# A change to a kernel

A Trainium2 kernel in raw Bass. Each change is traced through the code before it is run; then its result is given, and at the end why.

## The inputs

From the reference program:

~~~python
D_MODEL = 1024
BATCH = 1
SEQ = 512
DEPTH = 1
CHUNK = 64
MIX_WIDTH = D_MODEL
A_HEADS = 8
A_KV_HEADS = 2
A_HEAD_DIM = 64
A_WIDTH = A_HEADS * A_HEAD_DIM
WINDOW = 128
WINDOW_CHUNKS = max(1, round(WINDOW / CHUNK))
B_HEADS = 4
B_KEY_DIM = 128
B_VAL_DIM = 128
B_WIDTH = B_HEADS * B_VAL_DIM
ROPE_BASE = 10000.0
GN_EPS = 1e-5
REL_BUCKETS = 32
REL_MAX_DIST = 128
N_GROUPS = 4
EXPERTS_PER_GROUP = 4
N_EXPERTS = N_GROUPS * EXPERTS_PER_GROUP
TOP_K_IN_GROUP = 2
D_EXPERT = 512
RMS_EPS = 1e-6
IN_SPLITS = [A_WIDTH, A_KV_HEADS * A_HEAD_DIM, A_KV_HEADS * A_HEAD_DIM,
             B_HEADS * B_KEY_DIM, B_HEADS * B_KEY_DIM, B_WIDTH, B_WIDTH]
IN_COLS = sum(IN_SPLITS)
kernel_name = "hymba_swa_sink_retention_hier_moe"
_drawn_inputs = setup_inputs
def setup_inputs(seed: int = 0) -> dict:
    key = jax.random.key(seed)
    ks = jax.random.split(key, 17)
    f = jnp.float32
    nrm = lambda k, shape, s: jax.random.normal(k, shape, f) * s
    return {
        "x": nrm(ks[0], (BATCH, SEQ, D_MODEL), 1.0),
        "norm1_g": 1.0 + nrm(ks[1], (DEPTH, D_MODEL), 0.01),
        "w_in": nrm(ks[2], (DEPTH, D_MODEL, IN_COLS), D_MODEL ** -0.5),
        "attn_sinks": nrm(ks[3], (DEPTH, A_HEADS), 0.5),
        "rel_bias": nrm(ks[4], (REL_BUCKETS, A_HEADS), 0.5),
        "ret_gn_g": 1.0 + nrm(ks[5], (DEPTH, B_WIDTH), 0.01),
        "w_out": nrm(ks[6], (DEPTH, MIX_WIDTH, D_MODEL), MIX_WIDTH ** -0.5),
        "norm2_g": 1.0 + nrm(ks[7], (DEPTH, D_MODEL), 0.01),
        "router_group_w": nrm(ks[8], (DEPTH, D_MODEL, N_GROUPS), D_MODEL ** -0.5),
        "router_group_b": nrm(ks[9], (DEPTH, N_GROUPS), 0.01),
        "router_expert_w": nrm(ks[10], (DEPTH, D_MODEL, N_EXPERTS), D_MODEL ** -0.5),
        "router_expert_b": nrm(ks[11], (DEPTH, N_EXPERTS), 0.01),
        "w_gate": nrm(ks[12], (DEPTH, N_EXPERTS, D_MODEL, D_EXPERT), D_MODEL ** -0.5),
        "w_up": nrm(ks[13], (DEPTH, N_EXPERTS, D_MODEL, D_EXPERT), D_MODEL ** -0.5),
        "w_down": nrm(ks[14], (DEPTH, N_EXPERTS, D_EXPERT, D_MODEL), D_EXPERT ** -0.5),
        "final_norm_g": 1.0 + nrm(ks[15], (D_MODEL,), 0.01),
    }
def setup_inputs(seed=0):
    import zlib
    import numpy as np
    out = dict(_drawn_inputs(seed))
    spreads = {}
    factors = {'norm1_g': 3.044,
     'attn_sinks': 64.0,
     'ret_gn_g': 5.344,
     'norm2_g': 4.455,
     'router_group_b': 36.768,
     'router_expert_b': 16.765,
     'final_norm_g': 32.846}
    for name, (base, spread) in spreads.items():
        noise = np.random.default_rng([zlib.crc32(name.encode()), seed]).standard_normal(out[name].shape)
        drawn = base * np.exp(spread * noise) if base else spread * noise
        out[name] = __import__('jax').numpy.asarray(drawn.astype(out[name].dtype))
    for name, factor in factors.items():
        out[name] = (out[name] * factor).astype(out[name].dtype)
    return out
~~~

## The kernel

This version passes the check below. Parts that the changes do not touch are left out, as marked.

~~~python
from contextlib import ExitStack
import math
import numpy as np
import concourse.bass as bass
from concourse import mybir
P = 128
ALU = mybir.AluOpType
ACT = mybir.ActivationFunctionType
F32 = mybir.dt.float32
F32R = mybir.dt.float32r
I32 = mybir.dt.int32
BF16 = mybir.dt.bfloat16
AX_X = mybir.AxisListType.X
D = 1024
S = 512
T = S // P
KD = D // P
# ... lines 18 to 21 left out
E = N_GROUPS * PER_GROUP
# ... lines 23 to 30 left out
GRAN = 2048
SEG = 512
NA, NB, NO = 3, 8, 4
N1 = NA + NB + NO
RING1, RING2, SPLIT = 4, 12, 3
# ... lines 36 to 42 stand in the diff
C_UPPER, C_COS, C_DECAY, C_BUCKET, C_END = 340, 468, 980, 2004, 2324
O_QA, O_KA, O_VA = 8192, 10240, 10752
# ... lines 45 to 49 left out
O_GAIN = 26624
# ... lines 51 to 82 left out
def used_value(g):
    return tile_value(g, T - 1) if g < N1 else 4 * N1 + (g - N1 + 1)
# ... lines 85 to 88 left out
def build(nc, x, norm1_g, w_in, attn_sinks, rel_bias, ret_gn_g, w_out, norm2_g, rg_w, rg_b, re_w, re_b,
          w_gate, w_up, w_down, final_g, table, out):
    ctx = ExitStack()
    with ctx:
        cursor = [(nc.sbuf_base + 63) // 64 * 64]
        def sb(name, width, dt=F32):
            t = nc.alloc_sbuf_tensor_at(name, [P, width], dt, offset=cursor[0])
            start = cursor[0]
            cursor[0] += (width * 4 + 31) // 32 * 32
            return t, start
        def sem(name):
            return ctx.enter_context(nc.semaphore(name))
        def dram(name, shape, dt):
            return nc.dram_tensor(name, shape, dt, kind="Internal").ap()
        hi_ring, _ = sb("hi_ring", SPLIT * GRAN, F32R)
        lo_ring, _ = sb("lo_ring", SPLIT * GRAN, F32R)
        act_hi, at_hi = sb("act_hi", 4096, F32R)
        act_lo, at_lo = sb("act_lo", 4096, F32R)
        res, _ = sb("res", T * D)
# ... lines 108 to 114 stand in the diff
        meta_out, _ = sb("meta_out", T * 2 * 4, I32)
        slot_idx, _ = sb("slot_idx", 2 * T, I32)
# ... lines 117 to 123 stand in the diff
        silu_g = nc.alloc_sbuf_tensor_at("silu_g", [P, F], F32, offset=at_hi + 3584 * 4)
        hid = nc.alloc_sbuf_tensor_at("hid", [P, F], F32, offset=at_lo + 3584 * 4)
        ps = ctx.enter_context(nc.psum_tensor("ps", [P, 8, 512], F32))
        def region(o, n):
            return arena[:, o:o + n]
        ident = keep[:, C_IDENT:C_IDENT + P]
# ... lines 130 to 161 left out
        gain_cols = over[:, T * N_LOGITS:T * N_LOGITS + 2 * KD].bitcast(F32)
        gain1_col, gain2_col = gain_cols[:, 0:KD], gain_cols[:, KD:2 * KD]
        h2_buf = [region(O_XG, D), region(O_XG + D, D)]
        gain2 = region(O_GAIN, D)
# ... lines 166 to 171 stand in the diff
        tokens = stat[:, 24:24 + 2 * T]
# ... lines 173 to 178 stand in the diff
        joined = [region(10 * GRAN + i * D, D) for i in range(2)]
        res_t = res[:, :].rearrange("p (t d) -> p t d", t=T)
        ht_hi = act_hi[:, :].rearrange("p (k s) -> p k s", k=KD)
        ht_lo = act_lo[:, :].rearrange("p (k s) -> p k s", k=KD)
        xt = [(act_hi[:, b * D:(b + 1) * D].rearrange("p (k s) -> p k s", k=KD),
# ... lines 184 to 198 left out
        records = act_lo[:, 3584:4096].rearrange("p (t k e f) -> p k t e f", t=T, k=2, f=4)
        bn_raw = norm_tmp[:, 0:T * 6].rearrange("p (t c) -> p t c", t=T)
        bn_mv = norm_tmp[:, 24:24 + T * 2].rearrange("p (t c) -> p t c", t=T)
        gn_r = norm_tmp[:, 32:32 + T]
# ... lines 203 to 208 stand in the diff
        out_v = out.rearrange("b (t p) d -> t p (b d)", p=P)
# ... lines 210 to 217 stand in the diff
        rw_scaled = sem("rw_scaled")
        sinks_in, cos_in, rel_in, bias_in = sem("sinks_in"), sem("cos_in"), sem("rel_in"), sem("bias_in")
        gain_rows_in, gains_turned, gains_set = sem("gain_rows_in"), sem("gains_turned"), sem("gains_set")
        gain_in, keep_in, ident_in = sem("gain_in"), sem("keep_in"), sem("ident_in")
        w1_in = [sem(f"w1_in{s}") for s in range(RING1)]
        w2_in = [sem(f"w2_in{s}") for s in range(RING2)]
        hi_done, lo_done, mm_done = sem("hi_done"), sem("lo_done"), sem("mm_done")
# ... lines 225 to 245 left out
        sent_set, sent_out, meta_set, meta_sent = (
            sem(n) for n in ("sent_set", "sent_out", "meta_set", "meta_sent"))
# ... lines 248 to 253 stand in the diff
        down_ready = sem("down_ready")
        y_in = [sem(f"y_in{t}") for t in range(T)]
# ... lines 256 to 260 left out
        idx_ready, x3_ready, pool_passed = sem("idx_ready"), sem("x3_ready"), sem("pool_passed")
        unit_passed = sem("unit_passed")
        over_set, ov_w, ov_info, ov_rows, ov_sent, ov_pe, ov_act, ov_dve = (
            sem(n) for n in ("over_set", "ov_w", "ov_info", "ov_rows", "ov_sent", "ov_pe", "ov_act", "ov_dve"))
# ... lines 265 to 267 left out
        def long_lists(eng, unit, first=None, after=None, otherwise=None):
            eng.wait_ge(over_set, 1)
            total = eng.value_load(over[0:1, 2 * UNITS:2 * UNITS + 1], min_val=0, max_val=UNITS)
            with eng.If(total > 0):
# ... lines 272 to 275 left out
                with eng.Fori(0, S // P - 1) as r:
                    with eng.Fori(0, E) as e:
                        flag = eng.value_load(over[0:1, bass.ds(r * E + e, 1)], min_val=0, max_val=1)
                        with eng.If(flag > 0):
# ... lines 280 to 282 left out
                            eng.sem_inc(unit_passed, 1)
# ... lines 284 to 288 left out
        def raw(slot):
            return arena[:, slot * GRAN:(slot + 1) * GRAN]
# ... lines 291 to 308 left out
        def as_chunks(ap, n=SEG):
            return ap.rearrange("p (k n) -> p k n", n=n)
        block = ctx.enter_context(nc.Block())
        @block.sync
        def _(sp):
            def load_x(t):
                sp.dma_start(res_t[:, t, :], x_v[t]).then_inc(x_in[t], 16)
            def load1(g):
                if g >= RING1:
                    sp.wait_ge(lo_done, split_value(g - RING1))
# ... lines 319 to 343 left out
                sp.dma_start(dst, src).then_inc(w1_in[slot1(g)], 16)
            load_x(0)
            sp.dma_start(ident, table[:, C_IDENT:C_IDENT + P]).then_inc(ident_in, 16)
# ... lines 347 to 351 left out
            sp.dma_start(keep[:, P:C_KEEP], table[:, P:C_KEEP]).then_inc(keep_in, 16)
            for g in range(2, N1):
                load1(g)
            def load_expert(kind, e, half, slot):
                w = {"g": w_gate_v, "u": w_up_v}
# ... lines 357 to 363 stand in the diff
                return (-1, 0, 1, 0, 1, 2)[s // 2]
            for n in range(RING2):
                kind, e = ("g", 0) if n < 2 else (kind_of(n), expert_shift(n))
                if n < RING1:
                    sp.wait_ge(lo_done, split_value(N1 - RING1 + (n - N1) % RING1))
                elif n == RING1:
                    sp.wait_ge(m_turned, T)
                    sp.wait_ge(m_lo, T)
                elif n == O_P // GRAN:
                    sp.wait_ge(lg_ready, 2 * T)
                if n == RING2 - 4:
                    sp.wait_ge(rows_in[0], 16)
                if n in (RING1 + 1, RING1 + 3):
                    sp.wait_ge(h2_out[(n - RING1) // 2], 16)
                load_expert(kind, e, n % 2, n)
            with sp.Fori(1, E // 2 - 1) as q:
                for s in range(RING2):
                    sp.wait_ge(lo_done, q * RING2 + (split_value(N1 + s + RING2) - 2 * RING2))
                    load_expert(kind_of(s), q * 2 + expert_shift(s), s % 2, s)
            for s in range(RING2):
                sp.wait_ge(lo_done, split_value(N1 + N2 - 2 * RING2 + s))
                if s < 6:
                    load_expert(kind_of(s), E - 2 + expert_shift(s), s % 2, s)
                else:
                    kind, e = (("u", E - 1), ("d", E - 2), ("d", E - 1))[(s - 6) // 2]
                    load_expert(kind, e, s % 2, s)
# ... lines 390 to 397 stand in the diff
                for t in range(T):
                    for k in range(2):
                        sp.dma_start(raw(t)[:, k * D:(k + 1) * D],
                                     y_dram[k * S + t * P:k * S + (t + 1) * P, :]).then_inc(y_in[t], 16)
            long_lists(sp, load_unit, after=load_rows)
            for t in range(T):
                sp.wait_ge(o_final, t + 1)
                sp.dma_start(out_v[t], res_t[:, t, :]).then_inc(out_sent, 16)
            sp.wait_ge(out_sent, 16 * T)
        @block.gpsimd
        def _(pool):
            for i, g in enumerate((norm1_g, norm2_g)):
                pool.dma_start(gain_rows[KD * i:KD * (i + 1), :], bass.AP(g.tensor, 0, [[P, KD], [1, P]])).then_inc(gain_rows_in, 16)
            pool.dma_start(bucket[0:REL_BUCKETS, :], table[0:REL_BUCKETS, C_BUCKET:C_END]).then_inc(rel_in, 16)
            pool.dma_start(rel_w[0:REL_BUCKETS, :], rel_bias).then_inc(rel_in, 16)
            nc.gpsimd.memset(sentinel, NO_ROW).then_inc(sent_set, 1)
            nc.gpsimd.iota(meta_rec[:, :, :, 0], [[P, T], [0, 2]], base=0, channel_multiplier=1).then_inc(meta_set, 1)
            nc.gpsimd.iota(meta_rec[:, :, :, 1], [[P, T], [S, 2]], base=0, channel_multiplier=1).then_inc(meta_set, 1)
# ... lines 416 to 422 left out
            pool.dma_start(sinks[:, :], bass.AP(attn_sinks.tensor, 0, [[0, P], [1, 8]])).then_inc(sinks_in, 16)
# ... lines 424 to 426 left out
            pool.dma_start(gn_g, bass.AP(ret_gn_g.tensor, 0, [[0, P], [1, 512]])).then_inc(cos_in, 16)
            pool.wait_ge(rel_out, 16)
            pool.dma_start(skew_dram, bass.AP(rel_dram.tensor, 0, [[0, P], [1, A_HEADS * REL_LEN]])).then_inc(skew_out, 16)
# ... lines 430 to 433 left out
            pool.dma_start(rbias[:, 0:N_GROUPS], bass.AP(rg_b.tensor, 0, [[0, P], [1, N_GROUPS]])).then_inc(rbias_in, 16)
            pool.dma_start(rbias[:, N_GROUPS:], bass.AP(re_b.tensor, 0, [[0, P], [1, E]])).then_inc(rbias_in, 16)
# ... lines 436 to 442 left out
            pool.dma_start(gain2, bass.AP(norm2_g.tensor, 0, [[0, P], [1, D]])).then_inc(gain_in, 16)
            def index_records(i, t0, t1):
                pool.wait_ge(hot_ready, i)
                for f in range(2):
                    nc.gpsimd.tensor_tensor(records[:, :, t0:t1, :, f], pair_tiles[:, :, t0:t1, :],
                                            index_tiles[:, :, t0:t1, f:f + 1].to_broadcast([P, 2, t1 - t0, E]),
                                            ALU.mult).then_inc(index_ready, 1)
            for t in range(T - 1):
                pool.wait_ge(h2_ready, t + 1)
                pool.dma_start(h2_dram[t * P:(t + 1) * P, :], h2_buf[t % 2]).then_inc(h2_out[t % 2], 16)
            index_records(1, 0, EARLY)
            pool.wait_ge(h2_ready, T)
# ... lines 455 to 467 stand in the diff
                with pool.If(more > 1):
                    with pool.If(more > 2):
                        move(P)
                    with pool.Else():
                        move(3 * QUARTER)
                with pool.Else():
                    with pool.If(more > 0):
                        move(2 * QUARTER)
# ... lines 476 to 487 stand in the diff
                    y[0:n, :], None, bounds_check=last_row, oob_is_err=False).then_inc(y_sent[b], 16))
            def scatter(b, e):
                pool.wait_ge(y_scaled, e * 2 + 2)
                pool.sem_inc(pool_passed, 1)
# ... lines 492 to 499 stand in the diff
                nc.gpsimd.tensor_copy(row_info[:, 4 * b:4 * b + 3], meta[:, bass.ds(e * 4, 3)]).then_inc(info_ready, 1)
                pool.wait_ge(info_ready, e + 1)
                if not last:
                    scatter(b, e)
            pool.wait_ge(x_turned, 2)
            pool.wait_ge(rows_in[0], 16)
# ... lines 506 to 509 left out
            with pool.Fori(1, E // 2 - 2) as q:
                for b in range(2):
# ... lines 512 to 517 stand in the diff
                pool.wait_ge(ov_info, c * 16 + 16)
                pool.sem_inc(pool_passed, 1)
                pool.indirect_dma_start(x_rows[0], None, h2_dram, bass.IndirectOffsetOnAxis(ap=ov_row[:, 0:1], axis=0),
                                        bounds_check=last_token, oob_is_err=False).then_inc(ov_rows, 16)
                pool.wait_ge(ov_act, c * 4 + 4)
                pool.sem_inc(pool_passed, 1)
# ... lines 524 to 526 left out
            def write_records():
                pool.wait_ge(last_joined, 2)
                pool.sem_inc(pool_passed, 1)
# ... lines 530 to 540 left out
            def add_slabs():
                for b in range(2):
                    pool.wait_ge(y_sent[b], 16 * (E // 2 - 1))
                for k in range(2):
                    for t in range(T):
                        if k:
                            pool.wait_ge(y_in[t], 16)
                        pool.dma_start(res_t[:, t, :], y_dram[k * S + t * P:k * S + (t + 1) * P, :],
                                       accum_op=ALU.add).then_inc(y_in[t], 16)
            long_lists(pool, traffic_unit, first=write_records, otherwise=add_slabs)
        @block.scalar
        def _(act):
            def split_piece(g, piece):
                if piece == 0:
                    if g < N1:
                        act.wait_ge(w1_in[slot1(g)], w1_value(g))
                    else:
                        act.wait_ge(w2_in[g - N1], 16)
                    if g >= SPLIT:
                        act.wait_ge(mm_done, used_value(g - SPLIT))
                if g == 0 and piece == 0:
                    act.wait_ge(gains_set, 1)
                src, dst, _ = piece_views(g, piece)
# ... lines 564 to 661 left out
            for g, t in STEPS:
# ... lines 663 to 676 left out
                if g in VG_LAST:
                    pair = VG_LAST.index(g)
                    act.wait_ge(mm_done, tile_value(g, t))
# ... lines 680 to 723 left out
            nc.scalar.activation(stat[:, 47:48], eps[:, 0:1], ACT.Silu)
            def split(n, n12, uses):
# ... lines 726 to 747 stand in the diff
                                             ACT.Copy).then_inc(hid_hi, 1)
                    if c == 4:
                        act.wait_ge(mm_done, e * PER_E + used_value(N1 + 5))
                        nc.scalar.activation(silu_g[:, :], ps[:, 0, :], ACT.Silu).then_inc(silu_ready, 1)
                if last_two:
                    return
                if not first:
                    act.wait_ge(y_sent[b], e * 8 - 8 * b)
                act.wait_ge(info_ready, e + 1)
                for a in range(2):
                    if a == 0:
                        act.wait_ge(down_ready, e + 1)
                    else:
                        act.wait_ge(mm_done, e * PER_E + used_value(N1 + 7))
                    nc.scalar.activation(y_buf[b][:, a * 512:(a + 1) * 512], ps[:, 2 + a, :], ACT.Copy,
                                         scale=row_info[:, 4 * b + 2:4 * b + 3].bitcast(F32)).then_inc(y_scaled, 1)
            split(2, 2, 16)
            for a in range(2):
                act.wait_ge(x_turned, a + 1)
                nc.scalar.activation(xt[0][0][:, 4 * a:4 * a + 4, :],
                                     ps[:, 4 + a, :].rearrange("p (k s) -> p k s", k=4), ACT.Copy).then_inc(x_hi, 1)
            split(3, 3, 16)
            act.wait_ge(over_set, 1)
            act.wait_ge(mm_done, used_value(N1 + 1))
# ... lines 772 to 780 left out
            nc.scalar.activation(last_t[0], ps[:, 6, :].rearrange("p (k s) -> p k s", k=KF), ACT.Copy).then_inc(hid_hi, 1)
            split(N2 - 1, RING2 - 1, 16 * (E // 2))
            for i in range(2):
# ... lines 784 to 786 left out
                for a in range(2):
                    if a == 0:
                        act.wait_ge(down_ready, E - 1 + i)
                    else:
                        act.wait_ge(mm_done, used_value(N1 + N2 - 3 + 2 * i))
# ... lines 792 to 813 left out
        def _(dve):
            steps = [0]
            def step_done(ins):
                steps[0] += 1
                ins.then_inc(dve_step, 1)
                dve.wait_ge(dve_step, steps[0])
# ... lines 820 to 834 left out
            def row_lo(dst, bank, src_hi, ready, wait, done):
                dve.wait_ge(ready, wait)
                nc.vector.tensor_tensor(dst, ps[:, bank, :].rearrange("p (k s) -> p k s", k=4),
# ... lines 838 to 843 stand in the diff
            def turned_lo(t, b):
                row_lo(ht_lo[:, 4 * b:4 * b + 4, t * P:(t + 1) * P], 4 + t, ht_hi[:, 4 * b:4 * b + 4, t * P:(t + 1) * P],
# ... lines 846 to 848 left out
            nc.vector.tensor_copy(gain_cols, ps[:, 7, 0:2 * KD]).then_inc(gains_set, 1)
# ... lines 850 to 875 left out
            def softmax_logits(u):
# ... lines 877 to 893 left out
                nc.vector.tensor_tensor(sink_d[kv], sinks[:, heads], top, ALU.add).then_inc(logit_ready, 1)
# ... lines 895 to 908 left out
            def rotate(n):
                t = n % T
                v = ps[:, t, :].rearrange("p (h a c) -> p h a c", a=2, c=B_DIM // 2)
                own = rot[n % 2 if n < T else 0]
# ... lines 913 to 1021 left out
            def find_ranks(t0, t1, ahead):
                last = t1 == T
# ... lines 1024 to 1033 left out
            for g, t in STEPS:
# ... lines 1035 to 1058 left out
                if g in VG_LAST:
                    pair = VG_LAST.index(g)
                    if pair:
                        dve.wait_ge(silu_done, pair * T + t + 1)
                        nc.vector.tensor_tensor(gb[:, t, :], gb[:, t, :], gn_g[:, 256 * pair:256 * pair + 256],
                                                ALU.mult).then_inc(g_ready, 1)
                if k == SILU_SLOT + 1:
                    dve.wait_ge(silu_done, T)
                    nc.vector.tensor_tensor(gb, gb, gn_g[:, 0:256].unsqueeze(1).to_broadcast([P, T, 256]),
                                            ALU.mult).then_inc(g_ready, T)
# ... lines 1069 to 1081 left out
                if g in (N1 - 3, N1 - 1):
                    cols = (g - N1 + 3) // 2
                    dve.wait_ge(mm_done, tile_value(g, t))
                    v = res_t[:, t, cols * 512:cols * 512 + 512]
                    nc.vector.tensor_tensor(v, v, ps[:, t, :], ALU.add).then_inc(x2_ready, 1)
# ... lines 1087 to 1091 left out
                    gate(0, EARLY)
            def split(n, n12):
# ... lines 1094 to 1102 stand in the diff
            gate(EARLY, T)
            mark(1)
            find_ranks(EARLY, T, ps[:, 2, 0:(T - EARLY) * E])
            for t in range(EARLY, T):
                mark(t)
# ... lines 1108 to 1113 stand in the diff
            diff_tiles = top_diff.rearrange("p (t g j) -> p t g j", t=T, g=N_GROUPS)
            step_done(nc.vector.tensor_tensor(diff_tiles, diff_tiles, lg[:, :, 1:, :], ALU.mult))
# ... lines 1116 to 1121 stand in the diff
                step_done(nc.vector.scalar_tensor_tensor(quarters, count, float(QUARTER * i), quarters,
                                                         ALU.is_gt, ALU.add))
# ... lines 1124 to 1130 left out
            step_done(nc.vector.tensor_tensor(weight_lo, weight_flat, weight_hi.bitcast(F32), ALU.subtract))
            for f, part in ((2, weight_hi), (3, weight_lo)):
                nc.vector.tensor_tensor(records[:, :, :, :, f], pair_tiles,
# ... lines 1134 to 1140 stand in the diff
                                    .unsqueeze(2), AX_X, ALU.add).then_inc(info_made, 1)
            step_done(nc.vector.tensor_tensor(picked, pair_hot, slot_base.unsqueeze(1).to_broadcast([P, 2, T * E]),
                                              ALU.mult))
# ... lines 1144 to 1157 left out
            while shift < UNITS:
                a, b = flags[cur], flags[1 - cur]
                nc.vector.tensor_copy(b[:, 0:shift], a[:, 0:shift])
# ... lines 1161 to 1182 stand in the diff
            split(N2 - 2, RING2 - 2)
            row_lo(last_t[1], 6, last_t[0], hid_hi, E, hid_lo)
# ... lines 1185 to 1195 left out
            for i in range(2):
                for t in range(T):
                    c = i * T + t
                    nc.vector.tensor_scalar(tokens[:, c:c + 1], meta[:, 4 * (E - 2 + i):4 * (E - 2 + i) + 1], -float(t * P),
                                            None, ALU.add).then_inc(tokens_set, 1)
# ... lines 1201 to 1206 left out
            def gate_unit(r, e, c):
                dve.wait_ge(ov_act, c * 4 + 2)
                nc.vector.tensor_tensor(hid[:, :], silu_g[:, :], ps[:, 1, :], ALU.mult).then_inc(ov_dve, 1)
            def norm_out(t, rows=None):
# ... lines 1211 to 1214 left out
                if t == 0:
                    dve.wait_ge(gain_in, 32)
# ... lines 1217 to 1223 left out
            def join_last():
                last_rows_lo(1)
                dve.wait_ge(last_lo, 4)
                for i in range(2):
                    y_hi, y_lo = (v.bitcast(F32) for v in last_y[i])
                    nc.vector.tensor_tensor(joined[i], y_hi, y_lo, ALU.add).then_inc(last_joined, 1)
            def finish():
                for t in range(T + 1):
                    if t < T:
                        v = res_t[:, t, :]
                        dve.wait_ge(y_in[t], 32)
                        nc.vector.tensor_tensor(v, v, raw(t)[:, 0:D], ALU.add).then_inc(y_added, 1)
# ... lines 1236 to 1255 left out
        def _(pe):
# ... lines 1257 to 1260 left out
            def turn(bank, blocks):
                for i, blk in enumerate(blocks):
                    ins = nc.tensor.transpose(ps[:, bank, i * P:(i + 1) * P], blk, ident)
                return ins
            def keep_clock(n, bank):
                w = hi(N1)
                for _ in range(n):
                    nc.tensor.matmul(ps[:, bank, :], w[:, 0:P], w[:, 0:SEG], start=True, stop=True)
# ... lines 1269 to 1354 left out
            def turn_rot(n):
# ... lines 1356 to 1362 left out
                own = rot[n % 2 if n < T else 0]
# ... lines 1364 to 1507 left out
            keep_clock(1, 0)
            pe.wait_ge(index_ready, 4)
            for t in range(EARLY, T):
# ... lines 1511 to 1523 stand in the diff
                    ins = triple(ps[:, bank, :], acts[0][:, k0 + k, :], acts[1][:, k0 + k, :],
                                 as_chunks(hi(N1 + n12))[:, k, :], as_chunks(lo(N1 + n12))[:, k, :],
                                 start and k == 0, stop and k == 3)
                ins.then_inc(mm_done, 1)
            def down_half(bank, acts, half, n, n12):
# ... lines 1529 to 1536 left out
                ins.then_inc(mm_done, 1)
            def turn_hid():
                turn(6, [hid[:, i * P:(i + 1) * P] for i in range(4)]).then_inc(hid_turned, 1)
            def step(b, e, first=False, last_two=False):
                n = e * PER_E + 2
                def at(c):
                    return n + c, (2 + PER_E * b + c) % RING2
# ... lines 1544 to 1552 stand in the diff
                if not first:
                    pe.wait_ge(hid_lo, e)
                turn_hid()
                product(0, xt[1 - b], 4, *at(3), False, True)
                if last_two:
                    product(1, xt[1 - b], 0, *at(4), True, False)
                    product(1, xt[1 - b], 4, *at(5), False, True)
                pe.wait_ge(hid_lo, e + 1)
                if not first:
                    pe.wait_ge(y_scaled, e * 2)
                c = 6 if last_two else 4
                down_half(2, hid_t, 0, *at(c))
                if last_two:
                    pe.wait_ge(hid_ready, e + 2)
                    turn_hid()
                down_half(2, hid_t, 1, *at(c + 1))
                if last_two:
                    pe.wait_ge(hid_lo, e + 2)
                    down_half(4, last_t, 0, *at(8))
# ... lines 1572 to 1578 stand in the diff
            ins.then_inc(weights_made, 1)
            pe.wait_ge(x_lo, 1)
            product(0, xt[0], 0, 0, 0, True, False)
            pe.wait_ge(x_lo, 2)
# ... lines 1583 to 1585 left out
            with pe.Fori(1, E // 2 - 1) as q:
                for b in range(2):
                    step(b, q * 2 + b)
            step(0, E - 2, last_two=True)
# ... lines 1590 to 1596 stand in the diff
                for i in range(2):
                    for k in range(KD):
                        ins = nc.tensor.matmul(ps[:, i, :], ov_xt[:, k, :], as_chunks(raw(2 * i + k // 4))[:, k % 4, :],
# ... lines 1600 to 1602 left out
                turn(6, [hid[:, i * P:(i + 1) * P] for i in range(4)]).then_inc(ov_pe, 1)
# ... lines 1604 to 1646 left out
    half = B_DIM // 2
# ... lines 1648 to 1675 left out
        args.append(nc.dram_tensor(name, a.shape, mybir.dt.from_np(a.dtype), kind="ExternalInput").ap())
# ... lines 1677 to 1680 left out
~~~

## The check

Each version is built for the chip and then run in the instruction-level simulator with its race detector on. The run must end, and the outputs must be finite and agree with the reference within bounds. A version can fail by a data race, a semaphore race, a deadlock, NaN or inf, wrong values, a read of memory that it has not written, or a refusal by the build. The simulator fills memory that was never written with NaN and refuses most reads of bytes that still belong to an earlier tile. The race detector takes semaphore waits and drains, with what follows from them, as order. Queue order serves between TensorE's matmuls and transposes, except in the row-tile case below; on another engine it does not order a compute instruction's write after an earlier compute instruction's read, whatever the distance. It also counts as data races, when nothing orders them, two engines on one PSUM bank and 32-partition quadrant, reads included; two matmuls from different row tiles of one tiling mode into one bank and quadrant; and two Pool instructions in which different Q7 cores both read or both write the same 16 partitions, the cores being counted from each operand's start partition. A wait on an engine's compute instruction covers its earlier compute instructions. Most reads of SBUF or PSUM bytes last written under another tensor's name are refused, padding included.

## Change 1, to the kernel above

~~~diff
--- before.py
+++ after.py
@@ -36,7 +36,9 @@
 PER_E = 6
 N2 = PER_E * E
 UNITS = (S // P - 1) * E
-QUARTER = P // 4
+QUADS = 4
+QUARTER = P // QUADS
+PIECE = D // QUADS
 START_FILL = (2, 4, 5)
 NO_ROW = 4096
 C_IDENT, C_ORDER, C_SLOT, C_DESC, C_KEEP = 0, 128, 256, 320, 340
@@ -108,7 +110,7 @@
         keep, _ = sb("keep", C_KEEP)
         arena, _ = sb("arena", ARENA)
         sinks, _ = sb("sinks", 8)
-        stat, _ = sb("stat", 48)
+        stat, _ = sb("stat", 50)
         norm_tmp, _ = sb("norm_tmp", 36)
         rbias, _ = sb("rbias", N_LOGITS)
         rw, _ = sb("rw", KD * N_LOGITS)
@@ -117,7 +119,7 @@
         meta, _ = sb("meta", E * 4, I32)
         count_w, _ = sb("count_w", P)
         over, _ = sb("over", 2 * UNITS + 1, I32)
-        gather_idx, _ = sb("gather_idx", 2, I32)
+        gather_idx, _ = sb("gather_idx", 2 * QUADS, I32)
         row_info, _ = sb("row_info", 2 * 4, I32)
         y_buf = [nc.alloc_sbuf_tensor_at("y0", [P, D], F32, offset=at_hi + 2560 * 4),
                  nc.alloc_sbuf_tensor_at("y1", [P, D], F32, offset=at_lo + 2560 * 4)]
@@ -166,6 +168,9 @@
         x2t = [region(O_P, D).rearrange("p (k s) -> p k s", k=KD),
                region(O_PT, D).rearrange("p (k s) -> p k s", k=KD)]
         x_rows = h2_buf
+        x_pieces = [v.rearrange("p (j f k) -> p k j f", j=QUADS, k=KD) for v in x_rows]
+        x_cols = x_rows[0].rearrange("s (p k) -> s k p", k=KD)
+        x_raw = gain2
         sentinel = region(O_MIX, 256).bitcast(I32)
         upper = region(O_MIX + 256, P)
         zeros = region(O_MIX + 3 * D, 512)
@@ -173,6 +178,9 @@
         half_sq, half_mean = stat[:, 28:28 + T], stat[:, 32:32 + T]
         index_kt = norm_tmp[:, 0:4 * T].rearrange("p (c f) -> p c f", f=2)
         lg = over[:, 0:T * N_LOGITS].bitcast(F32).rearrange("p (t g j) -> p t g j", t=T, j=PER_GROUP)
+        piece_idx, piece_base = rw[:, 0:E * QUADS].bitcast(I32), stat[:, 48:50]
+        list_f = norm_tmp[:, 16:16 + E]
+        quad_v = piece_idx[:, :].rearrange("p (e j) -> p e j", j=QUADS)
         pick = [v[:, F:2 * F].rearrange("p (t s) -> p t s", t=T) for v in (act_hi, act_lo)]
         last_t = (act_hi[:, 0:F].rearrange("p (k s) -> p k s", k=KF), act_lo[:, 0:F].rearrange("p (k s) -> p k s", k=KF))
         last_y = [(act_hi[:, o:o + D], act_lo[:, o:o + D]) for o in (D, 2560)]
@@ -203,6 +211,7 @@
         rel_dram = dram("rel_dram", (A_HEADS, REL_LEN), F32)
         skew_dram = dram("skew_dram", (P, A_HEADS * REL_LEN), F32)
         h2_dram = dram("h2_dram", (S, D), F32)
+        h2_pieces = h2_dram.rearrange("s (q c) -> (s q) c", q=QUADS)
         y_dram = dram("y_dram", (2 * S, D), F32)
         meta_dram = dram("meta_dram", (S * E, 4), I32)
         x_v = x.rearrange("b (t p) d -> t p (b d)", p=P)
@@ -210,8 +219,8 @@
         w_in_v = w_in.rearrange("a (k p) n -> p (a k) n", p=P)
         w_out_v = w_out.rearrange("a (k p) n -> p (a k) n", p=P)
         w_out_heads = w_out.rearrange("a (k p) n -> p (a k) n", p=A_DIM)
-        w_gate_v = w_gate.rearrange("a e (k p) n -> (a e) p k n", p=P)
-        w_up_v = w_up.rearrange("a e (k p) n -> (a e) p k n", p=P)
+        w_gate_v = w_gate.rearrange("a e (p h k) n -> (a e) p h (k n)", h=2, p=P)
+        w_up_v = w_up.rearrange("a e (p h k) n -> (a e) p h (k n)", h=2, p=P)
         w_down_v = w_down.rearrange("a e (k p) n -> (a e) p k n", p=P)
         x_in = [sem(f"x_in{t}") for t in range(T)]
         rw_in, rbias_in = sem("rw_in"), sem("rbias_in")
@@ -248,6 +257,8 @@
         rows_in = [sem("rows_in0"), sem("rows_in1")]
         y_sent = [sem("y_sent0"), sem("y_sent1")]
         x_turned, x_hi, x_lo = sem("x_turned"), sem("x_hi"), sem("x_lo")
+        rows_turned, list_copied, quads_made, quads_ready, base_set = (
+            sem(n) for n in ("rows_turned", "list_copied", "quads_made", "quads_ready", "base_set"))
         silu_ready, hid_ready, hid_turned, hid_hi, hid_lo = (
             sem(n) for n in ("silu_ready", "hid_ready", "hid_turned", "hid_hi", "hid_lo"))
         info_ready, y_scaled = sem("info_ready"), sem("y_scaled")
@@ -357,7 +368,7 @@
                 if kind == "d":
                     sp.dma_start(as_chunks(raw(slot), 2 * SEG), w_down_v[e][:, 2 * half:2 * half + 2, :]).then_inc(w2_in[slot], 16)
                 else:
-                    sp.dma_start(as_chunks(raw(slot)), w[kind][e][:, 4 * half:4 * half + 4, :]).then_inc(w2_in[slot], 16)
+                    sp.dma_start(raw(slot), w[kind][e][:, half, :]).then_inc(w2_in[slot], 16)
             def kind_of(s):
                 return ("d", "u", "g")[(s // 2) % 3]
             def expert_shift(s):
@@ -390,8 +401,8 @@
             def load_unit(r, e, c):
                 for half in range(2):
                     for i, w in enumerate((w_gate_v, w_up_v)):
-                        sp.dma_start(as_chunks(raw(2 * i + half)), w[bass.ds(e, 1), :, 4 * half:4 * half + 4, :]
-                                     .rearrange("e p k n -> (e p) k n")).then_inc(ov_w, 16)
+                        sp.dma_start(raw(2 * i + half), w[bass.ds(e, 1), :, half, :]
+                                     .rearrange("e p n -> (e p) n")).then_inc(ov_w, 16)
                     sp.dma_start(as_chunks(raw(4 + half), 2 * SEG), w_down_v[bass.ds(e, 1), :, 2 * half:2 * half + 2, :]
                                  .rearrange("e p k n -> (e p) k n")).then_inc(ov_w, 16)
             def load_rows():
@@ -455,13 +466,19 @@
             pool.dma_start(h2_dram[(T - 1) * P:, :], h2_buf[(T - 1) % 2]).then_inc(h2_out[(T - 1) % 2], 16)
             index_records(2, EARLY, T)
             last_token, last_row = pool.to_reg(S - 1), pool.to_reg(2 * S - 1)
+            last_piece = pool.to_reg(QUADS * S - 1)
             for b in range(2):
                 pool.wait_ge(h2_out[b], 16 * T // 2)
             pool.wait_ge(lists_ready, 1)
-            for b in range(2):
-                pool.indirect_dma_start(x_rows[b], None, h2_dram, bass.IndirectOffsetOnAxis(ap=meta[:, 4 * b:4 * b + 1], axis=0),
-                                        bounds_check=last_token, oob_is_err=False).then_inc(rows_in[b], 16)
-            pool.dma_start(gain2, bass.AP(final_g.tensor, 0, [[0, P], [1, D]])).then_inc(gain_in, 16)
+            pool.indirect_dma_start(x_rows[0], None, h2_dram, bass.IndirectOffsetOnAxis(ap=meta[:, 0:1], axis=0),
+                                    bounds_check=last_token, oob_is_err=False).then_inc(rows_in[0], 16)
+            def gather_pieces(b, idx):
+                for j in range(QUADS):
+                    pool.indirect_dma_start(x_rows[b][:, j * PIECE:(j + 1) * PIECE], None, h2_pieces,
+                                            bass.IndirectOffsetOnAxis(ap=idx[:, j:j + 1], axis=0),
+                                            bounds_check=last_piece, oob_is_err=False).then_inc(rows_in[b], 16)
+            pool.wait_ge(quads_ready, 1)
+            gather_pieces(1, piece_idx[:, QUADS:2 * QUADS])
             pool.wait_ge(info_made, 1)
             def by_length(e, move):
                 more = pool.value_load(meta[0:1, bass.ds(e * 4 + 3, 1)], min_val=0, max_val=3)
@@ -476,12 +493,11 @@
                     with pool.Else():
                         move(QUARTER)
             def gather(b, e):
-                nc.gpsimd.tensor_copy(gather_idx[:, b:b + 1], meta[:, bass.ds(e * 4, 1)]).then_inc(idx_ready, 1)
+                idx = gather_idx[:, QUADS * b:QUADS * b + QUADS]
+                nc.gpsimd.tensor_copy(idx, piece_idx[:, bass.ds(e * QUADS, QUADS)]).then_inc(idx_ready, 1)
                 pool.wait_ge(idx_ready, e - 1)
                 pool.sem_inc(pool_passed, 1)
-                by_length(e, lambda n: pool.indirect_dma_start(
-                    x_rows[b][0:n, :], None, h2_dram, bass.IndirectOffsetOnAxis(ap=gather_idx[0:n, b:b + 1], axis=0),
-                    bounds_check=last_token, oob_is_err=False).then_inc(rows_in[b], 16))
+                gather_pieces(b, idx)
             def send_rows(b, e, y):
                 by_length(e, lambda n: pool.indirect_dma_start(
                     y_dram, bass.IndirectOffsetOnAxis(ap=row_info[0:n, 4 * b + 1:4 * b + 2], axis=0),
@@ -492,8 +508,8 @@
                 send_rows(b, e, y_buf[b])
             def traffic(b, e, gather_next, reuse, last=False):
                 if gather_next:
-                    pool.wait_ge(x_turned, e * 2 + 4)
-                    pool.wait_ge(rows_in[1 - b], e * 8 + (16 + 8 * b))
+                    pool.wait_ge(rows_turned, e + 1)
+                    pool.wait_ge(rows_in[1 - b], e * 32 + (64 - 16 * b))
                     gather(1 - b, e + 3)
                 if reuse:
                     pool.wait_ge(y_sent[b], e * 8 - 8 * b)
@@ -512,6 +528,8 @@
                     traffic(b, q * 2 + b, True, True)
             for e in range(E - 4, E):
                 traffic(e % 2, e, e + 3 < E, True, last=(e >= E - 2))
+            pool.wait_ge(x_lo, E + 1)
+            pool.dma_start(gain2, bass.AP(final_g.tensor, 0, [[0, P], [1, D]])).then_inc(gain_in, 16)
             def traffic_unit(r, e, c):
                 pool.dma_start(ov_row, bass.AP(meta_dram.tensor, r * (P * E * 4) + e * 4 + P * E * 4,
                                                [[E * 4, P], [1, 4]])).then_inc(ov_info, 16)
@@ -726,22 +744,17 @@
                 act.wait_ge(w2_in[n12], uses)
                 act.wait_ge(mm_done, n + (used_value(N1 - SPLIT + n12 + RING2) - n12 - RING2))
                 nc.scalar.activation(hi(N1 + n12), raw(n12), ACT.Copy).then_inc(hi_done, 1)
-            def rows_hi(e1):
-                for b in range(2):
-                    act.wait_ge(x_turned, e1 * 2 + b + 1)
-                    nc.scalar.activation(x_part(e1, 0)[:, 4 * b:4 * b + 4, :],
-                                         ps[:, 4 + b, :].rearrange("p (k s) -> p k s", k=4), ACT.Copy).then_inc(x_hi, 1)
+            def rows_hi(b, e):
+                act.wait_ge(rows_turned, e)
+                nc.scalar.activation(act_hi[:, b * D:(b + 1) * D], x_raw, ACT.Copy).then_inc(x_hi, 1)
             def step(b, e, q, first=False, last_two=False):
                 n = e * PER_E + 4
+                if not first or b:
+                    act.wait_ge(mm_done, e * PER_E + (used_value(N1 + 3) - PER_E))
+                rows_hi(1 - b, e + 1)
                 for c in range(PER_E):
                     n12 = (4 + PER_E * b + c) % RING2
                     split(n + c, n12, q * 16 + 16 * (1 + (4 + PER_E * b + c) // RING2))
-                    if c == 0:
-                        for a in range(2):
-                            act.wait_ge(x_turned, e * 2 + 3 + a)
-                            nc.scalar.activation(xt[1 - b][0][:, 4 * a:4 * a + 4, :],
-                                                 ps[:, 4 + a, :].rearrange("p (k s) -> p k s", k=4),
-                                                 ACT.Copy).then_inc(x_hi, 1)
                     if c == 2:
                         act.wait_ge(hid_turned, e + 1)
                         nc.scalar.activation(hid_t[0], ps[:, 6, :].rearrange("p (k s) -> p k s", k=KF),
@@ -838,6 +851,10 @@
                                         src_hi.bitcast(F32), ALU.subtract).then_inc(done, 1)
             nc.vector.memset(eps[:, 0:1], RMS_EPS).then_inc(eps_set, 1)
             nc.vector.memset(eps[:, 1:2], GN_EPS).then_inc(eps_set, 1)
+            step_done(nc.vector.memset(piece_base[:, 1:2], float(QUADS * NO_ROW)))
+            for q in range(QUADS):
+                nc.vector.memset(piece_base[q * QUARTER:(q + 1) * QUARTER, 0:1], float(q)).then_inc(base_set, 1)
+                nc.vector.memset(piece_base[q * QUARTER:q * QUARTER + 1, 1:2], float(QUADS * S - 1)).then_inc(base_set, 1)
             def norm1(t):
                 inv_rms(t)
                 nc.vector.tensor_scalar(h_buf[t], res_t[:, t, :], rms[:, t:t + 1], None, ALU.mult).then_inc(h_ready, 1)
@@ -1094,9 +1111,17 @@
                 dve.wait_ge(hi_done, n + (split_value(N1 + n12 + RING2) - n12 - RING2))
                 nc.vector.tensor_tensor(lo(N1 + n12), raw(n12), hi(N1 + n12).bitcast(F32),
                                         ALU.subtract).then_inc(lo_done, 1)
-            def rows_lo(b, wait):
+            def first_rows_lo():
                 for a in range(2):
-                    row_lo(xt[b][1][:, 4 * a:4 * a + 4, :], 4 + a, xt[b][0][:, 4 * a:4 * a + 4, :], x_hi, wait + a, x_lo)
+                    row_lo(xt[0][1][:, 4 * a:4 * a + 4, :], 4 + a, xt[0][0][:, 4 * a:4 * a + 4, :], x_hi, 1 + a, x_lo)
+            def rows_lo(b, e):
+                dve.wait_ge(x_hi, e + 2)
+                nc.vector.tensor_tensor(act_lo[:, b * D:(b + 1) * D], x_raw, act_hi[:, b * D:(b + 1) * D].bitcast(F32),
+                                        ALU.subtract).then_inc(x_lo, 1)
+            def turn_rows(b, wait):
+                dve.wait_ge(rows_in[b], wait)
+                nc.vector.transpose(x_raw.rearrange("p (k j r) -> p k j r", k=KD, j=QUADS), x_pieces[b]
+                                    ).then_inc(rows_turned, 1)
             find_ranks(0, EARLY, ps[:, 1, 0:EARLY * E])
             mark(0)
             norm2(T - 1)
@@ -1108,6 +1133,8 @@
             dve.wait_ge(lists_made, 1)
             nc.vector.tensor_scalar(meta_v[:, :, 0:2], ps[:, 7, 0:2 * E].rearrange("p (e f) -> p e f", f=2), float(NO_ROW),
                                     None, ALU.add).then_inc(lists_ready, 1)
+            nc.vector.tensor_scalar(list_f, ps[:, 7, 0:2 * E].rearrange("p (e f) -> p e f", f=2)[:, :, 0], float(QUADS),
+                                    float(QUADS * NO_ROW), ALU.mult, ALU.add).then_inc(list_copied, 1)
             step_done(nc.vector.tensor_reduce(g_top, lg[:, :, 0, :], AX_X, ALU.max))
             nc.vector.tensor_tensor(g_exp, lg[:, :, 0, :], g_top.unsqueeze(2).to_broadcast([P, T, 4]), ALU.subtract)
             step_done(nc.vector.tensor_tensor(top_diff, pair_hot[:, 1, :], pair_hot[:, 0, :], ALU.subtract))
@@ -1116,6 +1143,10 @@
             nc.vector.tensor_reduce(ratio, top_diff.rearrange("p (t e) -> p t e", t=T), AX_X, ALU.add).then_inc(gate_d, 1)
             for piece in range(4):
                 split_piece(N1 + 1, piece)
+            dve.wait_ge(quads_made, 1)
+            dve.wait_ge(base_set, 2 * QUADS)
+            nc.vector.tensor_scalar(quad_v, ps[:, 6, 0:QUADS * E].rearrange("p (j e) -> p e j", e=E),
+                                    piece_base[:, 0:1], piece_base[:, 1:2], ALU.add, ALU.min).then_inc(quads_ready, 1)
             step_done(nc.vector.tensor_copy(count, ps[:, 2, (T - EARLY) * E:(T - EARLY + 1) * E]))
             step_done(nc.vector.tensor_scalar(quarters, count, float(QUARTER), None, ALU.is_gt))
             for i in (2, 3):
@@ -1134,7 +1165,7 @@
                                         part.bitcast(F32).rearrange("p (k t) -> p k t", k=2).unsqueeze(3)
                                         .to_broadcast([P, 2, T, E]),
                                         ALU.mult).then_inc(weights_set, 1)
-            rows_lo(0, 1)
+            first_rows_lo()
             split(2, 2)
             dve.wait_ge(weights_made, 1)
             nc.vector.tensor_reduce(meta_v[:, :, 2:3].bitcast(F32), ps[:, 3, 0:2 * E].rearrange("p (e f) -> p e f", f=2)
@@ -1161,22 +1192,24 @@
                 step_done(nc.vector.tensor_tensor(b[:, shift:], a[:, shift:], a[:, 0:UNITS - shift], ALU.add))
                 shift, cur = 2 * shift, 1 - cur
             nc.vector.tensor_copy(over[:, UNITS + 1:2 * UNITS + 1], flags[cur]).then_inc(over_set, 1)
-            def step(b, e):
+            def step(b, e, last=False):
+                rows_lo(1 - b, e + 1)
                 for c in range(PER_E):
                     split(e * PER_E + 4 + c, (4 + PER_E * b + c) % RING2)
-                    if c == 0:
-                        rows_lo(1 - b, e * 2 + 3)
+                    if c == 3 and not last:
+                        turn_rows(b, e * 32 + (80 + 16 * b))
                     if c == 1:
                         dve.wait_ge(silu_ready, e + 1)
                         dve.wait_ge(mm_done, e * PER_E + used_value(N1 + 3))
                         nc.vector.tensor_tensor(hid[:, :], silu_g[:, :], ps[:, 1, :], ALU.mult).then_inc(hid_ready, 1)
                     if c == 2:
                         row_lo(hid_t[1], 6, hid_t[0], hid_hi, e + 1, hid_lo)
+            turn_rows(1, 16 * QUADS)
             split(3, 3)
             with dve.Fori(0, E // 2 - 1) as q:
                 for b in range(2):
                     step(b, q * 2 + b)
-            step(0, E - 2)
+            step(0, E - 2, last=True)
             dve.wait_ge(silu_ready, E)
             dve.wait_ge(mm_done, used_value(N1 + N2 - 5))
             nc.vector.tensor_tensor(hid[:, :], silu_g[:, :], ps[:, 1, :], ALU.mult).then_inc(hid_ready, 1)
@@ -1511,13 +1544,14 @@
                 pe.wait_ge(onehot_ready, t + 1)
                 ins = list_fields(7, 0, t, False, t == T - 1)
             ins.then_inc(lists_made, 1)
-            keep_clock(21, 0)
-            def turn_rows(b, in_wait, bank_wait):
-                pe.wait_ge(rows_in[b], in_wait)
-                pe.wait_ge(x_lo, bank_wait)
-                for a in range(2):
-                    turn(4 + a, [x_rows[b][:, (4 * a + i) * P:(4 * a + i + 1) * P] for i in range(4)]
-                         ).then_inc(x_turned, 1)
+            pe.wait_ge(list_copied, 1)
+            for j in range(QUADS):
+                own = slice(j * QUARTER, (j + 1) * QUARTER)
+                for q in range(QUADS):
+                    ins = nc.tensor.matmul(ps[q * QUARTER:(q + 1) * QUARTER, 6, j * E:(j + 1) * E], ident[:, own], list_f,
+                                           start=True, stop=True)
+            ins.then_inc(quads_made, 1)
+            keep_clock(6, 0)
             def product(bank, acts, k0, n, n12, start, stop):
                 pe.wait_ge(lo_done, n + (split_value(N1 + n12 + RING2) - n12 - RING2))
                 for k in range(4):
@@ -1544,9 +1578,8 @@
                 if not first:
                     pe.wait_ge(hid_ready, e)
                 product(1, xt[b], 0, *at(0), True, False)
-                turn_rows(1 - b, e * 8 + (16 + 8 * b), e * 2 + 2)
                 product(1, xt[b], 4, *at(1), False, True)
-                pe.wait_ge(x_lo, e * 2 + 4)
+                pe.wait_ge(x_lo, e + 3)
                 pe.wait_ge(silu_ready, e + 1)
                 product(0, xt[1 - b], 0, *at(2), True, False)
                 pe.wait_ge(hid_ready, e + 1)
@@ -1572,7 +1605,7 @@
                     down_half(4, last_t, 1, *at(9))
             pe.wait_ge(rows_in[0], 16)
             for a in range(2):
-                turn(4 + a, [x_rows[0][:, (4 * a + i) * P:(4 * a + i + 1) * P] for i in range(4)]).then_inc(x_turned, 1)
+                turn(4 + a, [x_cols[:, 4 * a + i, :] for i in range(4)]).then_inc(x_turned, 1)
             pe.wait_ge(weights_set, 2)
             for t in range(T):
                 ins = list_fields(3, 2, t, t == 0, t == T - 1)
@@ -1590,7 +1623,7 @@
             def multiply_unit(r, e, c):
                 pe.wait_ge(ov_rows, c * 16 + 16)
                 for a in range(2):
-                    ins = turn(4 + a, [x_rows[0][:, (4 * a + i) * P:(4 * a + i + 1) * P] for i in range(4)])
+                    ins = turn(4 + a, [x_cols[:, 4 * a + i, :] for i in range(4)])
                 ins.then_inc(ov_pe, 1)
                 pe.wait_ge(ov_act, c * 4 + 1)
                 pe.wait_ge(ov_w, c * 96 + 96)
~~~

### Trace

1. Hunks in order.
- Constants: `QUADS = 4`, `QUARTER = 32`, `PIECE = 256`.
- `stat` grows from 48 to 50 words, `gather_idx` from 2 to 8.
- New views `x_pieces` and `x_cols` on `h2_buf`; `x_raw = gain2`.
- `piece_idx` on `rw[:, 0:64]` as I32, `piece_base = stat[:, 48:50]`, `list_f = norm_tmp[:, 16:32]`, `quad_v`.
- `h2_pieces`, shape (2048, 256).
- Gate and up weights read with d = p·8 + h·4 + k.
- Semaphores `rows_turned`, `list_copied`, `quads_made`, `quads_ready`, `base_set`.
- Two SP weight-load hunks take the new views.
- Pool: expert 0 gathered whole, expert 1 in four pieces; the `final_g` load leaves this spot.
- `gather` uses four pieces; new waits in `traffic`; `final_g` load behind `x_lo >= E + 1`.
- ACT: `rows_hi` copies `x_raw`; the PSUM copies at `c == 0` go.
- DVE: `piece_base` memsets, `rows_lo`, `turn_rows` (a vector transpose), `list_f`, `quad_v`, new `step`.
- PE: 16 small matmuls into bank 6; `turn_rows` removed; `x_lo` wait changed; strided `x_cols` transposes.

2. Index arithmetic. `ident[:, own].T @ list_f` puts list rows 32j..32j+31 on every quadrant q, at columns j·16..j·16+15. So `quad_v[32q+i, e, j] = 4·token(32j+i, e) + q`, clamped by `min`. An empty slot holds `NO_ROW`, giving 16384+q, clamped to 16384 (skipped by the bound 2047), or to 2047 on partitions 0, 32, 64, 96. Then `x_rows[32q+i, 256j+c] = h2[token(32j+i), 256q+c]`.

3. Does the transpose match the weights? With c = f·8 + k, `x_pieces[p, k, j, f]` is transposed in 32×32 blocks, the only form the Trainium skill (VectorE: DVE Perf Modes) gives that engine. The result is `x_raw[32q+f, k, j, i] = h2[token(32j+i), 8(32q+f)+k]`, so d = 8p + k, with column 32j+i. The weight view gives d = 8p + 4h + k', so chunk k = 4h + k' agrees. `x_cols[:, k, :]` holds d = 8p + k too. The layouts are consistent.

4. `rows_in` counts. Buffer 0 stands at 16 after expert 0, 80 after expert 2, 144 after expert 4. Buffer 1 stands at 64 after expert 1, 128 after expert 3.
- DVE `step(b, e)` turns expert e+2 at `e * 32 + (80 + 16 * b)`: e=0 gives 80, e=1 gives 128, e=2 gives 144, e=13 gives 512 = 8·64. Each is a full batch.
- Pool `traffic` gathers e+3 after `e * 32 + (64 - 16 * b)`: e=0 gives 64 on buffer 1, e=1 gives 80 on buffer 0, e=12 gives 448.
- `rows_turned >= e + 1` covers the turn of expert e+1, the last reader of that buffer. Both counts hold.
- SP's `rows_in[0] >= 16` could be met by pieces only if expert 2 were in flight with expert 0; Pool keeps `pool.wait_ge(rows_in[0], 16)` before the left-out lines 506 to 509.

5. `x_hi` and `x_lo`. Two increments come from expert 0, then one per expert, so expert e ends at e+2. `rows_lo(b, e)` waits `x_hi >= e + 2`; PE's `x_lo >= e + 3` is expert e+1. Expert 15 ends at 17 = `E + 1`, so the `final_g` load follows the last reads of `x_raw`. DVE's `turn_rows` rewrites `x_raw` after ACT's read, covered by the `x_hi` wait in the same step.

6. Same-engine reuse of `x_raw`. `rows_lo` reads it and `turn_rows` at `c == 3` overwrites it, with no printed DVE wait on `x_lo`. Is there an indirect chain? DVE `split(6e+7)` waits on ACT's split of the same piece, which waits `mm_done` on piece 6e+4, that is PE's `at(2)`. That product follows `pe.wait_ge(x_lo, e + 3)`, which closes the gap.

7. ACT's overwrite of `act_hi[:, b*D:...]`. The wait `e * PER_E + used_value(N1 + 3) - PER_E` names piece 6e−3. PE's step e−1 has n = 6e−4, so this is `at(1)`, the last product on `xt` of expert e−1. That piece needs splits issued in step e−2, so no cycle forms here.

8. `list_f` overlaps `bn_mv` (columns 24..31), whose users lie far earlier; `index_kt` ends at column 16. DVE reads bank 7 right after its own `lists_ready` read, behind `lists_made`. `rw` was last read by the router matmuls, which precede `quads_made` on PE. The new matmuls use all 128 rows, so they are column tiles of one row tile, and each is a complete group. Earlier users of bank 6 sit in left-out lines.

9. Deadlock test on `quads_made`. PE waits `list_copied`, which DVE posts directly after `lists_made`. DVE waits `quads_made` only after `split_piece(N1 + 1, ...)`. Pool's `quads_ready` wait precedes nothing that those splits visibly need. No cycle is visible.

10. `piece_base` memsets, run in order on DVE.
- First: `step_done(nc.vector.memset(piece_base[:, 1:2], ...))` writes column 49 on all partitions and is waited on.
- q=0: column 48 on partitions 0..31, then column 49 on partition 0. q=1..3 do the same from partitions 32, 64, 96.
- The column-49 writes overwrite the first memset and are ordered by the `step_done` wait. The others are disjoint.
- `base_set` reaches 8 = `2 * QUADS`, all from one engine. Start partitions are quadrant-aligned.

11. Unwritten rows. Skipped indices leave `x_rows` with old `h2_buf` data, written under `arena`, hence finite. Stale columns affect only empty slots, whose scatter index is out of bounds. `by_length` in `send_rows` is unchanged.

12. First write of `x_raw`. `turn_rows(1, 64)` overwrites the norm2 gain, last read in `norm2(T - 1)`, presumably on DVE. The chain runs `h2_ready` → Pool store → `h2_out` wait → gather → `rows_in[1]`, so the write is ordered after it.

13. Waits removed with PE's `turn_rows`.
- Banks 4 and 5 are now reused only by `down_half(4, last_t, ...)`. Expert 0's evacuation is covered by `pe.wait_ge(x_lo, 2)`.
- The old step waited `x_lo` only before its transposes, so `at(0)` loses nothing: expert e's `xt` was awaited in step e−1.
- `rows_lo` writing `act_lo` follows ACT's `mm_done` wait through `x_hi`.

14. Bank 6 after the `quad_v` read. The next write is `turn_hid`, behind `hid_ready`, a later DVE instruction, which covers the read. `quad_v` has one PSUM tensor input and two fp32 pointer scalars, and writes I32 to SBUF.

15. Pool neighbours. `tensor_copy(idx, piece_idx[...])` spans 128 partitions from 0 on both sides, so each core keeps its own 16. Rewriting `idx` follows the `rows_in[1 - b]` wait, which covers the gathers that read it. The read of `piece_idx` follows `quads_ready`.

16. Legality. The transpose has a 4-dimensional input with element stride 8 and 1024 elements per partition; the Trainium skill does not say whether the builder restricts this. The same holds for the output column tile at partition 96, though the skill (TensorE: Matmul & The Clock Gate) lists 0/32/64/96 as valid positions. Four DMAs share `rows_in[b]`, but every wait is on a batch total.

17. Weighing. No printed line shows a certain fault. The riskiest new access is the transpose overwriting `x_raw` after `rows_lo` read it, closed through `pe.wait_ge(x_lo, e + 3)` and the split chain. The residual risk is a builder refusal of the strided transpose, then an unseen race on bank 6 or `norm_tmp`. The forecast is a pass.

Verdict before the run: it passes the check (chance of passing: 62 in 100).

### Result

The version passed the check. It also gave the right result on a Trainium2 chip.

## Why change 1 passed

A near version failed with a data race:

~~~text
PsumBankConflict: PSUM bank conflict (core 0): PE WRITE(ps) and the earlier PE WRITE(ps) both use PSUM bank 6, partitions 0-31, and nothing orders them: the earlier instruction is PE instruction #1115 and engine PE is only synchronized with PE instructions through #1114. PSUM collision: two Tensor Engine matmuls from different row tiles (stationary operands at SBUF partitions 0 and 32, tiling mode 32x32) write the same PSUM bank quadrant (partitions 0-31 and 0-31) without ordering. The PE array runs different row tiles of one tiling mode concurrently; on trn2 this is NRT error 1004 (PSUM_COLLISION) at 4 or more fp32 columns per matmul and silently wrong sums at 1-2 columns.
[cut]
~~~

From that version to this one (the hunks that bear on the fault; 7 others are left out):

~~~diff
--- before.py
+++ after.py
@@ -1548,6 +1549,6 @@
                 own = slice(j * QUARTER, (j + 1) * QUARTER)
                 for q in range(QUADS):
-                    ins = nc.tensor.matmul(ps[q * QUARTER:(q + 1) * QUARTER, 6, j * E:(j + 1) * E], ident[own, own],
-                                           list_f[own, :], start=True, stop=True)
+                    ins = nc.tensor.matmul(ps[q * QUARTER:(q + 1) * QUARTER, 6, j * E:(j + 1) * E], ident[:, own], list_f,
+                                           start=True, stop=True)
             ins.then_inc(quads_made, 1)
             keep_clock(6, 0)
~~~

The easiest place to break is the set of 16 matmuls that copy the token lists into bank 6. For one `q`, the four values of `j` write the same bank and the same quadrant, at columns `j * E:(j + 1) * E`, with no wait between them.

The near version used `ident[own, own]` and `list_f[own, :]`, so `j` also chose the row tile. The message names stationary operands at partitions 0 and 32, tiling mode 32x32, both writing partitions 0-31 of bank 6: likely `j = 0` and `j = 1` with `q = 0`, each 16 columns wide.

The rule comes from the message, and the Trainium skill (PSUM — Partial Sum Buffer) agrees: different row tiles may not write one bank and quadrant at once, while column tiles on disjoint partitions may share a bank.

This version passes `ident[:, own], list_f`: all 128 rows from partition 0, one row tile, so queue order on TensorE serves. The identity's zeros select the same 32 list rows. Each matmul has `start=True, stop=True`, which by that page clears bits and not data, so earlier columns survive until DVE reads them after `dve.wait_ge(quads_made, 1)`. The near version with only this line changed was not run.

The trace in hindsight. Step 8 decided it: "The new matmuls use all 128 rows, so they are column tiles of one row tile". Step 13 is wrong in two places, neither of which broke the run: `multiply_unit` also writes banks 4 and 5, through `turn(4 + a, ...)`, and the old step waited on `x_lo` a second time after its transposes, at the removed `pe.wait_ge(x_lo, e * 2 + 4)`. Step 8 leaves out `bn_raw`, columns 0 to 23 of `norm_tmp`, which `list_f` overlaps as well. Step 8 rested on left-out lines for the earlier users of bank 6, `rw` and `bn_mv`; step 4 on the left-out Pool gathers; step 9 on the left-out `split_piece`; step 12 guessed "presumably on DVE"; steps 6 and 7 read piece numbers through the unprinted `split_value`. The result settles the doubts of steps 16 and 17: the strided `nc.vector.transpose` and the output at partition 96 built, the detector found no race on bank 6 or `norm_tmp`, and the chip run gave the right result.

To carry over. When a change adds small matmuls that share a PSUM bank, list for each the start partition of its operands and the quadrant of its output: two of one tiling mode with different operand start partitions and the same bank and quadrant need a wait or an explicit drain between them, separate banks, or a move to one row tile. Contracting over all 128 rows with a column slice of the identity keeps them in one row tile.
